# A change to a kernel

A Trainium2 kernel in raw Bass. Each change is traced through the code before it is run; then its result is given, and at the end why.

## The inputs

From the reference program:

~~~python
D_MODEL = 1024
BATCH = 1
SEQ = 512
DEPTH = 2
GRID_W = 64
CTX_LEN = 256
CHUNK = 128
A_HEADS = 4
A_HEAD_DIM = 128
A_W = A_HEADS * A_HEAD_DIM
B_GROUPS = 4
B_GROUP_DIM = 128
B_W = B_GROUPS * B_GROUP_DIM
AB_IN = 3 * A_W + 2 * B_W
AB_OUT = A_W + B_W
C_HEADS = 16
C_KV_HEADS = 4
C_GROUP = C_HEADS // C_KV_HEADS
C_HEAD_DIM = 64
C_Q_W = C_HEADS * C_HEAD_DIM
C_KV_W = C_KV_HEADS * C_HEAD_DIM
C_IN = 2 * C_Q_W + 2 * C_KV_W
WINDOW = 128
Q_BLOCK = 128
ROPE_BASE = 10000.0
NORM_EPS = 1e-6
NEG_INF = -1e30
N_EVEN = (DEPTH + 1) // 2
N_ODD = DEPTH // 2
DEPTH_2 = 1
N_META = 16
SSD_HEAD_DIM = 64
SSD_INNER = D_MODEL
SSD_HEADS = SSD_INNER // SSD_HEAD_DIM
SSD_GROUPS = 2
SSD_STATE = 128
SSD_CONV = 4
SB_HEAD_DIM = 64
SB_WIDTH = D_MODEL
SB_HEADS = SB_WIDTH // SB_HEAD_DIM
MIX_WIDTH = SSD_INNER + SB_WIDTH
D_FF = 256 * ((8 * D_MODEL // 3 + 255) // 256)
FFN_CONV = 3
EPS = 1e-6
XBC_WIDTH = SSD_INNER + 2 * SSD_GROUPS * SSD_STATE
OFF_Z = 0
OFF_XBC = OFF_Z + SSD_INNER
def setup_inputs(seed=0):
    out = dict(first_inputs(seed))
    for name, value in second_inputs(seed + 1).items():
        if name != "x":
            out[name + "_2"] = value
    return out
def setup_inputs(seed=0):
    import zlib
    import numpy as np
    out = dict(_drawn_inputs(seed))
    spreads = {}
    factors = {'ctx': 2.9,
     'norm_g': 5.743,
     'v_norm_g': 8.0,
     'spatial_b': 8.0,
     'sink_logit': 8.0,
     'ssd_conv_b_2': 6.845,
     'ffn_conv_b_2': 8.0}
    for name, (base, spread) in spreads.items():
        noise = np.random.default_rng([zlib.crc32(name.encode()), seed]).standard_normal(out[name].shape)
        drawn = base * np.exp(spread * noise) if base else spread * noise
        out[name] = __import__('jax').numpy.asarray(drawn.astype(out[name].dtype))
    for name, factor in factors.items():
        out[name] = (out[name] * factor).astype(out[name].dtype)
    return out
~~~

## The kernel

This version passes the check below. Parts that the changes do not touch are left out, as marked.

~~~python
from contextlib import ExitStack
import numpy as np
import concourse.bass as bass
from concourse import mybir
ALU = mybir.AluOpType
ACT = mybir.ActivationFunctionType
AX = mybir.AxisListType
F32 = mybir.dt.float32
F32R = mybir.dt.float32r
P = 128
D = 1024
KC = D // P
S = 512
CTX = 256
META = 16
SX = S + CTX
T2 = META + S
PAD = P - META
TP = PAD + T2
# ... lines 20 to 23 left out
NEG = -1e30
# ... lines 25 to 27 left out
HEAD = 64
ATT_SCALE = HEAD ** -0.5
ROPE_BASE = 10000.0
XBC = 1536
# ... lines 32 to 37 stand in the diff
STREAM = [("uv", 8, 1), ("ga", 4, 1), ("xb", 4, 1), ("gb", 4, 1), ("wo_ab", 8, 1),
          ("q", 8, 1), ("kv", 4, 1), ("gc", 8, 1), ("wo_c", 8, 1),
          ("z", 8, 1), ("xbc", 12, 1), ("dt", 1, 1), ("sb", 24, 1),
          ("wo_2", 16, 2), ("up", 44, 1), ("down", 16, 2)]
SLAB0, BLOCK0, SLABS, PER = {}, {}, {}, {}
# ... lines 43 to 51 left out
VEC_ROWS = (120, 102, 66)
OP_DONE = {"l0": 8, "y0": 16, "l1": 24, "y1": 32, "pre": 40, "ssd": 48, "sbn": 56, "ffn": 64}
class Steps:
    def __init__(self, eng, sem):
        self.eng, self.sem, self.n, self.i, self.per = eng, sem, 0, None, 0
# ... lines 57 to 64 stand in the diff
        assert self.n - self.at == self.per, (self.n - self.at, self.per)
        self.n = self.at + count * self.per
        self.i = None
def shape_constants():
    r = np.arange(P)
    ident = np.eye(P)
    tri = (r[:, None] <= r[None, :]) * 1.0
    at_or_after = np.where(r[None, :] >= r[:, None], 0.0, NEG)
    at_or_before = np.where(r[None, :] <= r[:, None], 0.0, NEG)
    before = np.where(r[None, :] < r[:, None], 0.0, NEG)
# ... lines 75 to 89 left out
    first, n = {}, 0
    for name, v in parts.items():
        first[name] = n
        n += v.shape[1]
    return np.ascontiguousarray(np.concatenate(list(parts.values()), 1).astype(np.float32)), first
CONST_FIRST = shape_constants()[1]
def two_blocks(nc, x, c, ctx, c_ctx, norm_g, ada_w, ada_b, w_in_ab, v_norm_g, spatial_w, spatial_b,
# ... lines 97 to 101 left out
    with stack:
# ... lines 103 to 105 left out
        def size(shape):
            return (int(np.prod(shape[1:])) * 4 + 31) // 32 * 32
# ... lines 108 to 115 left out
        cols = sb("cols", [P, 3, P])
        mod = sb("mod", [P, 48, 2])
        modg = sb("modg", [P, 2, 2, KC])
        ident = sb("ident", [P, P])
        tri = sb("tri", [P, P])
        at_or_after = sb("at_or_after", [P, P])
        at_or_before = sb("at_or_before", [P, P])
        before = sb("before", [P, P])
        before_meta = sb("before_meta", [P, META])
        ones = sb("ones", [P, P])
# ... lines 126 to 129 left out
        cond = sb("cond", [P, KC, 2])
# ... lines 131 to 139 left out
        stage0 = cursor[0]
        def plan(*items, start=None):
            at_ = stage0 if start is None else start
            made = []
            for name, shape, *dt in items:
                made.append(at(name, shape, at_, *dt))
                at_ += size(shape)
            assert at_ <= nc.sbuf_usable_end, (items[-1][0], at_, nc.sbuf_usable_end)
            return made
# ... lines 149 to 155 stand in the diff
            ("vt", [P, SX // P, S]), ("pq", [P, SX // P, 2 * P]), start=layer0)
# ... lines 157 to 171 stand in the diff
                                     ("zs", [P, KC, TP]), ("xbc", [P, XC + 1, TP]))
        mixer = stage0 + 2 * size([P, KC, T2]) + size([P, KC, TP]) + size([P, XC + 1, TP])
        y_hi, y_lo = plan(("y_hi", [P, 2 * KC, T2], F32R), ("y_lo", [P, 2 * KC, T2], F32R))
        (xst, b_tok, xdt, xdd, seg, cexp, prev, conv, dt_t, dt_k, adt, acs, dec, dtm, ysb) = plan(
# ... lines 176 to 195 left out
        ps = stack.enter_context(nc.psum_tensor("ps", [P, 8 * 512], F32))
        def bank(b, n=1):
            return ps[:, 512 * b:512 * (b + n)]
        gemm_ps = [bank(0, 2), bank(2, 2)]
        pair_ps = [bank(4, 2), bank(6, 2)]
# ... lines 201 to 207 stand in the diff
            conv_in conv_done dt_e dt_l dt_ready chunk_in chunk_turned chunk_scaled chunk_b chunk_acs dec_in dec_ready
            chunk_e seg_ready seg_e ssd_operands ssd_y ssd_state ssd_used
            sb_evac sb_vt sb_v sb_scores sb_in sb_l sb_d sb_wr sb_wt sb_wc sb_o sb_y
# ... lines 211 to 217 stand in the diff
        SMALL = 16 * 7
# ... lines 219 to 224 stand in the diff
            last = BLOCK0[name] + SLABS[name] // PER[name]
            eng.wait_ge(s_evac[0], 1 + (last + 1) // 2)
            eng.wait_ge(s_evac[1], 1 + last // 2)
# ... lines 228 to 246 left out
        def norm_sources(name, k):
            if name in ("l0", "l1"):
                layer = int(name[1])
# ... lines 250 to 253 left out
            src, gain = {"pre": (xT[:, k, :], "mix_pre"), "ssd": (zs[:, k, PAD:TP], "ssd_norm"),
# ... lines 255 to 305 left out
        def _(sp):
            for tile, rows in ((0, [(norm_g, "norm_g"), (ada_b, "ada_b"), (c, "c"), (c_ctx, "c_ctx"),
                                    (final_g, "final_g"), (mix_pre_g_2, "mix_pre"), (ssd_norm_g_2, "ssd_norm"),
                                    (sb_norm_g_2, "sb_norm"), (mix_post_g_2, "mix_post")]),
# ... lines 310 to 341 stand in the diff
                         allow_slow_non_contiguous=True).then_inc(s["small_in"], 16)
            d_by_half = ssd_d_2.rearrange("(k h) -> h k", h=2)
            for h in range(2):
                sp.dma_start(skip[HEAD * h:HEAD * h + HEAD, :], d_by_half[h].partition_broadcast(HEAD),
# ... lines 346 to 382 stand in the diff
            stream("z", plain(w_in_2, 0))
            stream("xbc", plain(w_in_2, OFF_XBC))
            stream("dt", lambda i, j: cols_of(w_in_2)[:, :, OFF_DT:OFF_DT + P])
            g0 = SLAB0["sb"]
            with sp.Fori(0, 4) as i:
                for j in range(6):
                    sp.wait_ge(s["split"], g0 + j - 1 + 6 * i)
                    c0 = (OFF_Q, OFF_K, OFF_V)[j % 3] + (j // 3) * P
                    sp.dma_start(raw[:, (g0 + j) % 2, :, :], cols_of(w_in_2)[:, :, bass.ds(i * 2 * P + c0, P)])\
                      .then_inc(s_raw[(g0 + j) % 2], 16)
            wo2 = w_out_2.rearrange("(h k p) n -> p h k n", h=2, p=P)
            g0 = SLAB0["wo_2"]
            with sp.Fori(0, KC) as i:
                for h in range(2):
                    sp.wait_ge(s["split"], g0 + h - 1 + 2 * i)
                    sp.dma_start(raw[:, (g0 + h) % 2, :, :], wo2[:, h, :, bass.ds(i * P, P)])\
                      .then_inc(s_raw[(g0 + h) % 2], 16)
            g0 = SLAB0["up"]
            with sp.Fori(0, FC) as i:
                for h in range(2):
                    sp.wait_ge(s["split"], g0 + h - 1 + 2 * i)
                    sp.dma_start(raw[:, (g0 + h) % 2, :, :], cols_of(w_up_2)[:, :, bass.ds(i * P + h * FF, P)])\
                      .then_inc(s_raw[(g0 + h) % 2], 16)
            wd = w_down_2.rearrange("(h k p) n -> p h k n", h=2, p=P)
            g0 = SLAB0["down"]
            sp.wait_ge(s["slab_done"], g0)
            for h in range(2):
                sp.dma_start(raw_d[:, h, :, :], wd[:, h, :, 0:P]).then_inc(s_rawd[h], 16)
            with sp.Fori(1, KC) as i:
                for h in range(2):
                    sp.wait_ge(s["split"], g0 + h - 1 + 2 * i)
                    sp.dma_start(raw_d[:, h, :, :], wd[:, h, :, bass.ds(i * P, P)]).then_inc(s_rawd[h], 16)
            for t in range(S // P):
                sp.wait_ge(s["out_ready"], t + 1)
                sp.dma_start(out[t * P:(t + 1) * P, :], y_out[:, t, :]).then_inc(s["stored"], 16)
            sp.wait_ge(s["stored"], 16 * (S // P))
        @block.gpsimd
        def _(pool):
            steps = Steps(pool, s["pool_steps"])
            nc.gpsimd.memset(ones[:, :], 1.0).then_inc(s["fill_ready"], 1)
            nc.gpsimd.memset(zeros[:, :], 0.0).then_inc(s["fill_ready"], 1)
            nc.gpsimd.memset(eps[:, :], EPS).then_inc(s["fill_ready"], 1)
            def split(r, hi, lo):
                pool.sem_inc(s["slab_taken"], 1)
                steps(nc.gpsimd.tensor_scalar(hi, r, 1.0, 0.0, ALU.mult, ALU.add))
                steps.wait()
                nc.gpsimd.tensor_tensor(lo, r, hi.bitcast(F32), ALU.subtract).then_inc(s["split"], 1)
            def slab(i, j, before_it):
                pool.wait_ge(s_raw[j], 16 * i + 16)
                if before_it:
                    pool.wait_ge(s["slab_done"], 2 * i + j - 1)
# ... lines 434 to 445 left out
            g0 = SLAB0["down"]
            pool.wait_ge(s["slab_done"], g0)
# ... lines 448 to 450 left out
            with pool.Fori(1, KC) as i:
                steps.begin(i - 1, 2)
                for j in range(2):
                    pool.wait_ge(s_rawd[j], 16 * i + 16)
                    pool.wait_ge(s["slab_done"], g0 + 2 * i + j - 1)
# ... lines 456 to 458 left out
        def _(act):
            steps = Steps(act, s["act_steps"])
            def norm_squares(name):
# ... lines 462 to 470 left out
                nc.scalar.activation(stat[:, 0:len(tiles)], pair_ps[1][:, 0:len(tiles)], ACT.Sqrt,
                                     bias=eps[:, 0:1], scale=1.0 / D).then_inc(s["std"], 1)
# ... lines 473 to 484 left out
            def evacuate(name, dst, src, func, scale=1.0):
                n, b0 = SLABS[name] // PER[name], BLOCK0[name]
                u = 2 if n % 2 == 0 else 1
                if n == 1:
                    act.wait_ge(s["slab_done"], block_done(name, 1))
                    nc.scalar.activation(dst(0), src(gemm_ps[b0 % 2]), func).then_inc(s_evac[b0 % 2], 1)
                    return
                with act.Fori(0, n // u) as i:
                    for j in range(u):
                        act.wait_ge(s["slab_done"], block_done(name, j + 1) + u * PER[name] * i)
                        nc.scalar.activation(dst(i * u + j), src(gemm_ps[(b0 + j) % 2]), func)\
# ... lines 496 to 510 stand in the diff
                return ps_[:, 0:SX].unsqueeze(1)
            def zdst(b0):
                return lambda b: zT[:, bass.ds(b + b0, 1), :]
# ... lines 514 to 526 left out
            for k in range(KC):
                if k == 0:
                    act.wait_ge(s["ya_ready"], 4)
                    act.wait_ge(s["slab_done"], SLAB0["wo_ab"])
                if k >= 4:
                    act.wait_ge(s["yb_ready"], k - 3)
                nc.scalar.copy(op_hi[:, k, :], y0_chunk(k)).then_inc(s["op_hi"], 1)
# ... lines 534 to 606 left out
            g0 = SLAB0["sb"]
            def take(m, kind, done):
                act.wait_ge(s["slab_done"], done)
                dst, scale = ((qs, ATT_SCALE), (ks, 1.0), (vs, 1.0))[kind]
# ... lines 611 to 660 left out
            g0, b0 = SLAB0["up"], BLOCK0["up"]
            with act.Fori(0, FC) as i:
                act.wait_ge(s["slab_done"], g0 + 1 + 2 * i)
                act.wait_ge(s["ffn_used"], i + 1)
                nc.scalar.copy(two(gp[:, 2:2 + T2]), seg2(gemm_ps[b0 % 2])).then_inc(s_evac[b0 % 2], 1)
# ... lines 666 to 668 left out
                nc.scalar.copy(f_hi[:, bass.ds(i, 1), :], fgl[:, :].unsqueeze(1)).then_inc(s["ffn_hi"], 1)
# ... lines 670 to 674 left out
        def _(dve):
            steps = Steps(dve, s["dve_steps"])
            def norm_rstd(name):
                k0, tiles, _, _, _ = NORMS[name]
                dve.wait_ge(s["std"], k0 + 1)
                nc.vector.reciprocal(rstd[:, 0:len(tiles)], stat[:, 0:len(tiles)]).then_inc(s["rstd"], 1)
                dve.wait_ge(s["rstd_rows"], k0 + 1)
            def norm_operand(name):
# ... lines 683 to 685 left out
                for k in range(KC + 1):
                    if k < KC:
                        if k >= 3:
                            dve.wait_ge(s["op_ready"], hi0 + k - 2)
# ... lines 690 to 693 left out
                    if k >= 1:
                        dve.wait_ge(s["op_hi"], hi0 + k)
                        for _, c0, n, _, shift in norm_sources(name, k - 1):
                            o, h = lo[:, c + k - 1, c0:c0 + n], hi[:, c + k - 1, c0:c0 + n].bitcast(F32)
                            a = hp[:, (k - 1) % 3, c0:c0 + n]
                            if shift is None:
                                ins = nc.vector.tensor_tensor(o, a, h, ALU.subtract)
# ... lines 701 to 710 stand in the diff
            for k in range(0, KC, 2):
                dve.wait_ge(s["x_turned"], KC + k // 2 + 1)
                nc.vector.tensor_copy(ctxT[:, k:k + 2, :].rearrange("p k n -> p (k n)"),
                                      bank(k // 2 % 4)[:, :]).then_inc(s["x_ready"], 1)
# ... lines 715 to 736 stand in the diff
                if t:
                    dve.wait_ge(s["v_ready"], t)
# ... lines 739 to 741 left out
                dve.wait_ge(s["v_std"], t + 1)
                steps(nc.vector.reciprocal(mv[:, 3:4], mv[:, 2:3]))
# ... lines 744 to 749 stand in the diff
                nt = SX // P
                steps(nc.vector.scalar_tensor_tensor(
# ... lines 752 to 757 left out
                nc.vector.tensor_tensor(zT[:, h, :], zT[:, h, :], zT[:, 8 + h, :], ALU.mult).then_inc(s["ya_ready"], 1)
            for g in range(4):
# ... lines 760 to 762 left out
                nc.vector.scalar_tensor_tensor(zT[:, 12 + g, S:SX], f_ps[:, S:SX], float(np.sqrt(S / CTX)),
                                               zT[:, 16 + g, S:SX], ALU.mult, ALU.mult).then_inc(s["yb_ready"], 1)
            for k in range(KC):
                dve.wait_ge(s["op_hi"], OP_DONE["l0"] + k + 1)
# ... lines 767 to 769 left out
                nc.vector.tensor_tensor(op_lo[:, k, :], y0_chunk(k), op_hi[:, k, :].bitcast(F32), ALU.subtract)\
                  .then_inc(s["op_ready"], 1)
            def add_gated(name, layer, with_ctx):
                b0 = BLOCK0[name]
                with dve.Fori(0, KC // 2) as i:
                    for j in range(2):
                        dve.wait_ge(s["slab_done"], block_done(name, j + 1) + 2 * i)
# ... lines 777 to 781 left out
                        if with_ctx:
                            c_k = ctxT[:, bass.ds(2 * i + j, 1), :]
                            ins = nc.vector.scalar_tensor_tensor(c_k, o[:, S:SX].unsqueeze(1), gate[:, 0, 1:2], c_k,
                                                                 ALU.mult, ALU.add)
                        ins.then_inc(s_evac[(b0 + j) % 2], 1)
            add_gated("wo_ab", 0, True)
# ... lines 788 to 793 stand in the diff
            all_evacuated(dve, "q")
            with dve.Fori(0, KC) as i:
                steps.begin(i, 5)
# ... lines 797 to 817 left out
            for h in range(4):
                for half in range(2):
                    a = HEAD * (h % 2)
                    steps(nc.vector.tensor_copy(k_dup[HEAD * half:HEAD * half + HEAD, h, :],
                                                kv_t[a:a + HEAD, h // 2, :]))
            dve.wait_ge(s["vtok_turned"], 1)
            steps(nc.vector.tensor_copy(v_tok[:, :, :],
# ... lines 825 to 830 stand in the diff
            with dve.Fori(0, 4) as i:
                steps.begin(i, per)
# ... lines 833 to 837 left out
                dve.sem_inc(s["att_in"], 1)
                for u in range(nu + 1):
# ... lines 840 to 856 left out
                    if u >= 1:
# ... lines 858 to 864 left out
                        nc.vector.tensor_scalar(p_sb[:, v, 0:CTX + w], p_sb[:, v, 0:CTX + w], sm[:, v, 5:6], None,
                                                ALU.mult).then_inc(s["probs"], 1)
# ... lines 867 to 873 left out
            for k in range(KC):
                dve.wait_ge(s["op_hi"], OP_DONE["l1"] + k + 1)
                if k == 0:
                    dve.wait_ge(s["att_o"], 8)
                nc.vector.tensor_tensor(op_lo[:, k, 0:S], g_t[:, k, :], op_hi[:, k, 0:S].bitcast(F32), ALU.subtract)\
                  .then_inc(s["op_ready"], 1)
# ... lines 880 to 882 left out
            for k in range(KC):
                src, c0, n, gain, _ = norm_sources("final", k)[0]
# ... lines 885 to 1041 left out
            def add_normed(name, done):
                _, _, _, _, hp = NORMS[name]
                norm_rstd(name)
                for k in range(KC):
                    src, c0, n, gain, _ = norm_sources(name, k)[0]
# ... lines 1047 to 1059 left out
            g0, b0 = SLAB0["up"], BLOCK0["up"]
            with dve.Fori(0, FC) as i:
# ... lines 1062 to 1082 left out
                nc.vector.tensor_tensor(f_lo[:, bass.ds(i, 1), :], fgl[:, :].unsqueeze(1),
                                        f_hi[:, bass.ds(i, 1), :].bitcast(F32), ALU.subtract)\
                  .then_inc(s["op_ready"], 1)
# ... lines 1086 to 1092 left out
        def _(pe):
            mm = nc.tensor.matmul
            def norm_sums(name):
# ... lines 1096 to 1105 left out
                pe.sem_inc(s["ssq"], 1)
# ... lines 1107 to 1111 left out
            def products(o, hi, lo, w_h, w_l, kn, k0, segs, first, last, slab_end=True):
# ... lines 1113 to 1120 left out
                if slab_end:
                    ins.then_inc(s["slab_done"], 1)
            def gemm(name, hi, lo, segs, ring=(w_hi, w_lo), kn=KC):
                per, g0, b0 = PER[name], SLAB0[name], BLOCK0[name]
                n = SLABS[name] // per
                u = 2 if n % 2 == 0 else 1
                def body(i):
                    for jb in range(u):
                        b = b0 + jb
                        pe.wait_ge(s_evac[b % 2], 1 + b // 2 + (i if u == 2 else 0))
                        for h in range(per):
                            j = jb * per + h
                            slot = (g0 + j) % 2 if kn == KC else j % 2
                            pe.wait_ge(s["split"], g0 + j + 1 + u * per * i)
                            products(gemm_ps[b % 2], hi, lo, ring[0][:, slot, :, :], ring[1][:, slot, :, :], kn,
                                     h * kn, segs, h == 0, h == per - 1)
                if n == 1:
                    body(0)
# ... lines 1139 to 1148 stand in the diff
                    pe.wait_ge(s["x_ready"], k - 3)
                for t in range(S // P):
                    ins = nc.tensor.transpose(bank(k % 4)[:, t * P:(t + 1) * P], x_in[:, t, k * P:(k + 1) * P],
                                              ident[:, :])
                ins.then_inc(s["x_turned"], 1)
            for k in range(0, KC, 2):
                pe.wait_ge(s["x_ready"], 5 + k // 2)
# ... lines 1156 to 1160 left out
            pe.wait_ge(s["x_ready"], 9)
            for k in range(KC):
# ... lines 1163 to 1188 stand in the diff
                    pe.wait_ge(s["v_ready"], t - 1)
                for h in range(4):
# ... lines 1191 to 1197 stand in the diff
                    pe.wait_ge(s["ya_ready"], h - 1)
                for t in range(SX // P):
                    ins = mm(pair_ps[h % 2][:, t * P:(t + 1) * P], vt[:, t, h * P:(h + 1) * P], swT[:, h, :],
# ... lines 1201 to 1224 left out
            pe.wait_ge(s["op_ready"], OP_DONE["y0"])
            gemm("wo_ab", op_hi, op_lo, SEG_XC)
            norm_sums("l1")
            pe.wait_ge(s["op_ready"], OP_DONE["l1"])
# ... lines 1229 to 1232 left out
            for t in range(SX // P):
                for k in range(2):
# ... lines 1235 to 1241 stand in the diff
            with pe.Fori(0, 4) as i:
                pe.wait_ge(s["att_in"], i + 1)
# ... lines 1244 to 1274 left out
            pe.wait_ge(s["op_ready"], OP_DONE["y1"])
# ... lines 1276 to 1278 left out
            pe.wait_ge(s["op_ready"], OP_DONE["pre"])
# ... lines 1280 to 1313 left out
            g0 = SLAB0["sb"]
# ... lines 1315 to 1334 left out
            def sb_iteration(i, last):
                chunk = 0
                for u in range(SBN + 2):
# ... lines 1338 to 1363 left out
                    if u % len(SBU) == 0 and u < SBN:
                        m = u // len(SBU)
                        pe.wait_ge(s["sb_evac"], 3 * m + 3 + 6 * i)
                        for t in range(NT):
                            n, c0 = (META, 0) if t == 0 else (P, META + (t - 1) * P)
# ... lines 1369 to 1375 left out
                    if 1 <= u <= SBN:
# ... lines 1377 to 1381 left out
                        for t in range(blk + 1):
                            n, c0 = (META, 0) if t == 0 else (P, META + (t - 1) * P)
# ... lines 1384 to 1457 left out
    args.append(nc.dram_tensor("consts", arrays["consts"].shape, F32, kind="ExternalInput").ap())
# ... lines 1459 to 1461 left out
~~~

## The check

Each version is built for the chip and then run in the instruction-level simulator with its race detector on. The run must end, and the outputs must be finite and agree with the reference within bounds. A version can fail by a data race, a semaphore race, a deadlock, NaN or inf, wrong values, a read of memory that it has not written, or a refusal by the build. The simulator fills memory that was never written with NaN and refuses most reads of bytes that still belong to an earlier tile.

## Change 1, to the kernel above

~~~diff
--- before.py
+++ after.py
@@ -32,6 +32,9 @@
 XC = XBC // P
 OFF_XBC, OFF_DT = 1024, 2560
 OFF_Q, OFF_K, OFF_V = 2576, 3600, 4624
+ADA_FIRST = 4
+ADA_RING = 4
+ADA_L0, ADA_L1 = 28, 4
 ATT_BUFS = 4
 SB_BUFS = 3
 DK = 11
@@ -57,8 +60,9 @@
     def __call__(self, ins):
         self.n += 1
         ins.then_inc(self.sem, 1)
-    def wait(self):
-        self.eng.wait_ge(self.sem, self.n if self.i is None else self.n + self.i * self.per)
+    def wait(self, but=0):
+        n = self.n - but
+        self.eng.wait_ge(self.sem, n if self.i is None else n + self.i * self.per)
     def begin(self, i, per):
         self.i, self.per, self.at = i, per, self.n
     def end(self, count):
@@ -149,7 +153,6 @@
         ctxT, op_hi, op_lo = plan(("ctxT", [P, KC, CTX]), ("op_hi", [P, KC, SX], F32R),
                                   ("op_lo", [P, KC, SX], F32R))
         layer0 = stage0 + size([P, KC, CTX]) + 2 * size([P, KC, SX])
-        ada_ring, = plan(("ada_ring", [P, 8, KC, P]), start=stage0 + size([P, KC, CTX]))
         zT, dft_ch, dft_seq, sw, swT, s_bias, vt, pq = plan(
             ("zT", [P, 20, SX]), ("dft_ch", [P, 2 * P]), ("dft_seq", [P, S // P, 2, S]),
             ("sw", [P, 4, P]), ("swT", [P, 4, P]), ("s_bias", [P, 4, P]),
@@ -157,15 +160,25 @@
         x_in, ctx_in, meta_in, vec_in = plan(
             ("x_in", [P, S // P, D]), ("ctx_in", [P, CTX // P, D]), ("meta_in", [META, D]),
             ("vec_in", [P, 3, P]), start=layer0)
+        ada_first, m_rows, sq0, hp0 = plan(
+            ("ada_first", [P, ADA_FIRST - 1, KC, 4 * P]), ("m_rows", [2, ADA_FIRST * 4 * P]), ("sq0", [P, 2, SX]),
+            ("hp0", [P, 3, SX]),
+            start=layer0 + sum(size(s) for s in ([P, S // P, D], [P, CTX // P, D], [META, D], [P, 3, P])))
+        ada_ring, = plan(("ada_ring", [P, ADA_RING, KC, P]), start=layer0 + size([P, 20, SX]))
+        ada_acc, = plan(("ada_acc", [P, ADA_L0, 2, P]), start=(nc.sbuf_usable_end - size([P, ADA_L0, 2, P])) // 32 * 32)
         tail0 = layer0 + sum(size(s) for s in ([P, 20, SX], [P, 2 * P], [P, S // P, 2, S], [P, 4, P],
                                                [P, 4, P], [P, 4, P]))
-        sq0, hp0 = plan(("sq0", [P, 2, SX]), ("hp0", [P, 3, SX]), start=tail0)
         gmlp, = plan(("gmlp", [P, SX]), start=tail0 + size([P, SX // P, S]))
         q_t, kv_t, g_t, k_dup, v_tok, cos, sin, q_st, rot, k_st, v_st, p_sb, pT = plan(
             ("q_t", [P, KC, S]), ("kv_t", [P, 4, SX]), ("g_t", [P, KC, S]), ("k_dup", [P, 4, SX]),
             ("v_tok", [P, SX // P, CTX]), ("cos", [P, S]), ("sin", [P, S]), ("q_st", [P, 2, S]),
             ("rot", [P, 2, S]), ("k_st", [P, SX]), ("v_st", [P, SX // P, HEAD]),
             ("p_sb", [P, ATT_BUFS, 640]), ("pT", [P, 2, 640]), start=layer0)
+        ada_ring1, ada_acc1 = plan(
+            ("ada_ring1", [P, ADA_RING, KC, P]), ("ada_acc1", [P, ADA_L1, 2, P]),
+            start=layer0 + sum(size(s) for s in (
+                [P, KC, S], [P, 4, SX], [P, KC, S], [P, 4, SX], [P, SX // P, CTX], [P, S], [P, S], [P, 2, S],
+                [P, 2, S], [P, SX], [P, SX // P, HEAD])))
         sq1, hp1 = plan(("sq1", [P, 2, SX]), ("hp1", [P, 3, SX]),
                         start=layer0 + 2 * size([P, KC, S]) + size([P, 4, SX]))
         xn_hi, xn_lo, zs, xbc = plan(("xn_hi", [P, KC, T2], F32R), ("xn_lo", [P, KC, T2], F32R),
@@ -201,7 +214,7 @@
         def sem(name):
             return stack.enter_context(nc.semaphore(name))
         names = """vec_in x_in consts_in small_in vec_turned cols_ready cond_ready x_turned x_ready
-            ada_used mod_ready fill_ready raw0 raw1 rawd0 rawd1 split slab_done evac0 evac1 slab_taken
+            vec2_in ada_rows rows_taken rows_turned ada1_in ada_acc ada_sums mod_ready mod1_ready gate1_ready fill_ready raw0 raw1 rawd0 rawd1 split slab_done evac0 evac1 slab_taken
             sq sq_used ssq std rstd rstd_rows hp op_hi op_ready norm_done
             v_turned v_stat v_std v_ready sw_turned sw_ready spatial ya_ready ch_dft pq_ready seq_dft yb_ready
             rope_ready vtok_turned vtok_ready att_in scores nmax exps probs p_turned p_copied att_out att_o
@@ -211,7 +224,8 @@
             gate_conv gelu ffn_f ffn_hi ffn_used out_turned out_ready stored
             pe_gate act_steps dve_steps pool_steps""".split()
         s = {n: sem("s_" + n) for n in names}
-        s_ada_in = [sem(f"s_ada_in{j}") for j in range(8)]
+        s_ada_first = [sem(f"s_ada_first{j}") for j in range(ADA_FIRST)]
+        s_ada_in = [sem(f"s_ada_in{j}") for j in range(ADA_RING)]
         s_raw = [s["raw0"], s["raw1"]]
         s_rawd = [s["rawd0"], s["rawd1"]]
         s_evac = [s["evac0"], s["evac1"]]
@@ -219,6 +233,8 @@
         def col(name, k, n=1):
             i = COL[name] + k
             return cols[:, i // P, i % P:i % P + n]
+        def ada_rows_at(j):
+            return bank(7 if j % 2 == 0 else 3)[0:2, :]
         def block_done(name, n):
             return SLAB0[name] + n * PER[name]
         def all_evacuated(eng, name):
@@ -310,32 +326,29 @@
                                (1, [(ssd_conv_w_2, "conv_w"), (ssd_conv_b_2, "conv_b"), (ffn_conv_b_2, "ffn_b"),
                                     (ffn_pre_g_2, "ffn_pre"), (ffn_post_g_2, "ffn_post"), (v_norm_g, "v_norm")]),
                                (2, [(ffn_conv_w_2, "ffn_w")])):
+                if tile == 1:
+                    sp.dma_start(ident[:, :], consts[:, 0:P]).then_inc(s["consts_in"], 16)
+                    ada0 = ada_w[0].rearrange("(k p) n -> p k n", p=P)
+                    def ada_slab(j):
+                        sp.dma_start(ada_first[:, j % 3, :, :], ada0[:, :, j * 4 * P:(j + 1) * 4 * P])\
+                          .then_inc(s_ada_first[j], 16)
+                    ada_slab(0)
+                    sp.dma_start(x_in[:, :, :], x.rearrange("(t p) d -> p t d", p=P)).then_inc(s["x_in"], 16)
+                    sp.dma_start(ctx_in[:, :, :], ctx.rearrange("(t p) d -> p t d", p=P)).then_inc(s["x_in"], 16)
+                    sp.dma_start(meta_in[:, :], meta_tokens_2).then_inc(s["x_in"], 16)
+                    ada_slab(1)
+                    ada_slab(2)
+                    sp.wait_ge(s["ada_rows"], 1)
+                    ada_slab(3)
                 for src, name in rows:
                     n = src.shape[0] // P
                     r = COL[name] - P * tile
                     flat = src.rearrange("(k p) -> k p", p=P)
-                    sp.dma_start(vec_in[r:r + n, tile, :], flat).then_inc(s["vec_in"], 16)
-            for name, dst in (("ident", ident), ("tri", tri), ("at_or_after", at_or_after),
+                    sp.dma_start(vec_in[r:r + n, tile, :], flat).then_inc(s["vec2_in" if tile else "vec_in"], 16)
+            for name, dst in (("tri", tri), ("at_or_after", at_or_after),
                               ("at_or_before", at_or_before), ("before", before), ("before_meta", before_meta)):
                 f = CONST_FIRST[name]
                 sp.dma_start(dst[:, :], consts[:, f:f + dst.shape[1]]).then_inc(s["consts_in"], 16)
-            sp.dma_start(x_in[:, :, :], x.rearrange("(t p) d -> p t d", p=P)).then_inc(s["x_in"], 16)
-            sp.dma_start(ctx_in[:, :, :], ctx.rearrange("(t p) d -> p t d", p=P)).then_inc(s["x_in"], 16)
-            sp.dma_start(meta_in[:, :], meta_tokens_2).then_inc(s["x_in"], 16)
-            ada = [ada_w[layer].rearrange("(k p) n -> p k n", p=P) for layer in range(2)]
-            for layer in range(2):
-                with sp.Fori(0, 3) as i:
-                    for j in range(8):
-                        sp.wait_ge(s["ada_used"], 24 * layer + 8 * i + j + 1)
-                        sp.dma_start(ada_ring[:, j, :, :], ada[layer][:, :, bass.ds(i * 1024 + j * P, P)])\
-                          .then_inc(s_ada_in[j], 16)
-            f = CONST_FIRST["dft_ch"]
-            sp.dma_start(dft_ch[:, :], consts[:, f:f + 2 * P]).then_inc(s["small_in"], 16)
-            f = CONST_FIRST["dft_seq"]
-            sp.dma_start(dft_seq[:, :, :, :].rearrange("p a b n -> p (a b n)"),
-                         consts[:, f:f + 2 * S * S // P]).then_inc(s["small_in"], 16)
-            sp.dma_start(sw[:, :, :], spatial_w.rearrange("h q p -> q h p")).then_inc(s["small_in"], 16)
-            sp.dma_start(s_bias[:, :, :], spatial_b.partition_broadcast(P)).then_inc(s["small_in"], 16)
             sp.dma_start(sink[:, :], sink_logit.partition_broadcast(P)).then_inc(s["small_in"], 16)
             sp.dma_start(a_log[:, :], ssd_a_log_2.partition_broadcast(P)).then_inc(s["small_in"], 16)
             sp.dma_start(dt_bias[0:16, 0:1], ssd_dt_bias_2.rearrange("(h o) -> h o", o=1),
@@ -346,37 +359,60 @@
                              allow_slow_non_contiguous=True).then_inc(s["consts_in"], 16)
             def cols_of(w):
                 return w.rearrange("(k p) n -> p k n", p=P)
-            def stream(name, src):
+            def stream(name, src, begin=0, end=None, beside=None):
                 u = 2 if SLABS[name] % 2 == 0 else 1
                 g0 = SLAB0[name]
                 def load(i, j):
                     if not (isinstance(i, int) and g0 + j + u * i < 2):
                         sp.wait_ge(s["split"], g0 + j - 1 + u * i)
                     sp.dma_start(raw[:, (g0 + j) % 2, :, :], src(i, j)).then_inc(s_raw[(g0 + j) % 2], 16)
-                first = 0
-                if g0 == 0:
-                    load(0, 0)
-                    load(0, 1)
-                    first = 1
-                if SLABS[name] // u - first == 1:
-                    for j in range(u):
-                        load(first, j)
-                    return
-                with sp.Fori(first, SLABS[name] // u) as i:
+                def step(i):
                     for j in range(u):
                         load(i, j)
+                    if beside:
+                        beside(i)
+                end = SLABS[name] // u if end is None else end
+                if end - begin == 1:
+                    step(begin)
+                    return
+                with sp.Fori(begin, end) as i:
+                    step(i)
             def plain(w, c0):
                 return lambda i, j: cols_of(w)[:, :, bass.ds(i * 2 * P + (j * P + c0), P)]
-            stream("uv", plain(w_in_ab, 0))
-            stream("ga", plain(w_in_ab, 1024))
-            stream("xb", plain(w_in_ab, 1536))
+            def ada_beside(layer, c0, it0, ring, dma_sems):
+                w = ada_w[layer].rearrange("(k p) n -> p k n", p=P)
+                def load(i):
+                    for j in range(ADA_RING):
+                        sp.wait_ge(s["ada_acc"], ADA_RING * it0 + j + 1 + ADA_RING * i)
+                        sp.dma_start(ring[:, j, :, :], w[:, :, bass.ds(i * ADA_RING * P + (c0 + j * P), P)])\
+                          .then_inc(dma_sems[j], 16)
+                return load
+            stream("uv", plain(w_in_ab, 0), 0, 1)
+            sp.wait_ge(s["mod_ready"], 1)
+            stream("uv", plain(w_in_ab, 0), 1, 3, ada_beside(0, 2 * D - ADA_RING * P, -1, ada_ring, s_ada_in))
+            stream("uv", plain(w_in_ab, 0), 3, 4, ada_beside(1, -3 * ADA_RING * P, -1, ada_ring, s_ada_in))
+            stream("ga", plain(w_in_ab, 1024), beside=ada_beside(1, ADA_RING * P, 3, ada_ring, s_ada_in))
+            stream("xb", plain(w_in_ab, 1536), beside=ada_beside(1, 3 * ADA_RING * P, 5, ada_ring, s_ada_in))
             stream("gb", plain(w_in_ab, 2048))
+            sp.wait_ge(s["ada_acc"], ADA_RING + ADA_L0)
+            f = CONST_FIRST["dft_ch"]
+            sp.dma_start(dft_ch[:, :], consts[:, f:f + 2 * P]).then_inc(s["small_in"], 16)
+            f = CONST_FIRST["dft_seq"]
+            sp.dma_start(dft_seq[:, :, :, :].rearrange("p a b n -> p (a b n)"),
+                         consts[:, f:f + 2 * S * S // P]).then_inc(s["small_in"], 16)
+            sp.wait_ge(s["ada_sums"], 1)
+            sp.dma_start(sw[:, :, :], spatial_w.rearrange("h q p -> q h p")).then_inc(s["small_in"], 16)
+            sp.dma_start(s_bias[:, :, :], spatial_b.partition_broadcast(P)).then_inc(s["small_in"], 16)
             stream("wo_ab", plain(w_out_ab, 0))
-            sp.wait_ge(s["op_ready"], OP_DONE["l1"])
+            def second_layer(i):
+                sp.wait_ge(s["op_ready"], OP_DONE["l1"])
+                w = ada_w[1].rearrange("(k p) n -> p k n", p=P)
+                sp.dma_start(ada_ring1[:, bass.ds(i, 1), :, :].rearrange("p a k n -> p (a k) n"),
+                             w[:, :, bass.ds(i * P + (ADA_L0 - KC) * P, P)]).then_inc(s["ada1_in"], 16)
+            stream("q", plain(w_in_c, 0), beside=second_layer)
             for name, dst in (("cos", cos), ("sin", sin)):
                 f = CONST_FIRST[name]
                 sp.dma_start(dst[:, :], consts[:, f:f + S]).then_inc(s["consts_in"], 16)
-            stream("q", plain(w_in_c, 0))
             stream("kv", plain(w_in_c, 1024))
             stream("gc", plain(w_in_c, 1536))
             stream("wo_c", plain(w_out_c, 0))
@@ -496,15 +532,21 @@
                           .then_inc(s_evac[(b0 + j) % 2], 1)
             act.sem_inc(s_evac[0], 1)
             act.sem_inc(s_evac[1], 1)
-            act.sem_inc(s["ada_used"], 8)
+            act.sem_inc(s["ada_acc"], ADA_RING)
             act.sem_inc(s["conv_done"], 2)
             act.sem_inc(s["sb_y"], 1)
-            act.wait_ge(s["cols_ready"], 3)
+            act.wait_ge(s["cols_ready"], 1)
             for k, name in enumerate(("c", "c_ctx")):
                 nc.scalar.activation(cond[:, :, k], col(name, 0, KC), ACT.Silu).then_inc(s["cond_ready"], 1)
+            def take_rows(j):
+                act.wait_ge(s["ada_rows"], j + 1)
+                nc.scalar.copy(m_rows[:, j * 4 * P:(j + 1) * 4 * P], ada_rows_at(j)).then_inc(s["rows_taken"], 1)
+            take_rows(0)
             act.wait_ge(s["x_ready"], 13)
             act.wait_ge(s["fill_ready"], 3)
             norm_squares("l0")
+            for j in range(1, ADA_FIRST):
+                take_rows(j)
             act.wait_ge(s["mod_ready"], 1)
             norm_hi("l0")
             def wide(ps_):
@@ -701,10 +743,11 @@
                             else:
                                 ins = nc.vector.scalar_tensor_tensor(o, a, shift, h, ALU.add, ALU.subtract)
                         ins.then_inc(s["op_ready"], 1)
-            for v in range(3):
-                dve.wait_ge(s["vec_turned"], v + 1)
+            def take_cols(v, src):
+                dve.wait_ge(s["vec_turned"], 3 if v else 1)
                 r = VEC_ROWS[v]
-                nc.vector.tensor_copy(cols[:, v, 0:r], bank(4 + v)[:, 0:r]).then_inc(s["cols_ready"], 1)
+                nc.vector.tensor_copy(cols[:, v, 0:r], src[:, 0:r]).then_inc(s["cols_ready"], 1)
+            take_cols(0, bank(0))
             for k in range(KC):
                 dve.wait_ge(s["x_turned"], k + 1)
                 nc.vector.tensor_copy(lat(k), bank(k % 4)[:, :]).then_inc(s["x_ready"], 1)
@@ -715,22 +758,47 @@
             dve.wait_ge(s["x_turned"], 13)
             nc.vector.tensor_copy(xT[:, :, 0:META], bank(0)[:, 0:KC * META].rearrange("p (k n) -> p k n", k=KC))\
               .then_inc(s["x_ready"], 1)
-            dve.wait_ge(s["ada_used"], 8 + 48)
-            steps(nc.vector.tensor_tensor(mod[:, :, :], bank(7)[:, 0:96].rearrange("p (n c) -> p n c", c=2),
-                                          col("ada_b", 0, 48).unsqueeze(2).to_broadcast([P, 48, 2]), ALU.add))
-            steps.wait()
-            for layer in range(2):
+            norm_rstd("l0")
+            def modulation(n0, n, src):
+                steps(nc.vector.tensor_tensor(mod[:, n0:n0 + n, :], src.rearrange("p (n c) -> p n c", c=2),
+                                              col("ada_b", n0, n).unsqueeze(2).to_broadcast([P, n, 2]), ALU.add))
+                steps.wait()
+            def norm_gain(layer):
                 for k in range(2):
-                    ins = nc.vector.scalar_tensor_tensor(
+                    steps(nc.vector.scalar_tensor_tensor(
                         modg[:, layer, k, :], mod[:, 24 * layer + KC:24 * layer + 2 * KC, k], 1.0,
-                        col("norm_g", KC * layer, KC), ALU.add, ALU.mult)
-                    steps(ins)
-            steps.wait()
+                        col("norm_g", KC * layer, KC), ALU.add, ALU.mult))
+                steps.wait()
+            dve.wait_ge(s["rows_turned"], 1)
+            modulation(0, 2 * KC, bank(2)[:, 0:4 * KC])
+            norm_gain(0)
             dve.sem_inc(s["mod_ready"], 1)
-            norm_rstd("l0")
             norm_operand("l0")
-            dve.wait_ge(s["sw_turned"], 1)
-            nc.vector.tensor_copy(swT[:, :, :].rearrange("p h q -> p (h q)"), bank(7)[:, :]).then_inc(s["sw_ready"], 1)
+            for v in range(1, 3):
+                take_cols(v, bank(7)[:, (v - 1) * P:v * P])
+            def ada_products(w, acc):
+                for k in range(KC):
+                    for c_ in range(2):
+                        if k:
+                            steps.wait(but=1)
+                            steps(nc.vector.scalar_tensor_tensor(acc(c_), w[:, k, :], cond[:, k, c_:c_ + 1], acc(c_),
+                                                                 ALU.mult, ALU.add))
+                        else:
+                            steps(nc.vector.tensor_scalar(acc(c_), w[:, k, :], cond[:, k, c_:c_ + 1], None,
+                                                          ALU.mult))
+                steps.wait()
+                dve.sem_inc(s["ada_acc"], 1)
+            with dve.Fori(0, ADA_L0 // ADA_RING) as i:
+                steps.begin(i, ADA_RING * 2 * KC)
+                for j in range(ADA_RING):
+                    dve.wait_ge(s_ada_in[j], 16 + 16 * i)
+                    ada_products(ada_ring[:, j, :, :],
+                                 lambda c_: ada_acc[:, bass.ds(ADA_RING * i + j, 1), c_, :])
+                steps.end(ADA_L0 // ADA_RING)
+            dve.wait_ge(s["ada_sums"], 1)
+            modulation(2 * KC, ADA_L0, bank(6)[:, 0:2 * ADA_L0])
+            norm_gain(1)
+            dve.sem_inc(s["mod1_ready"], 1)
             for t in range(SX // P):
                 dve.wait_ge(s["v_turned"], t + 1)
                 v_ps = bank(4 + t % 2)[:, :]
@@ -744,6 +812,8 @@
                 steps.wait()
                 nc.vector.tensor_scalar(vt[:, t, :], v_ps, mv[:, 0:1], mv[:, 3:4], ALU.subtract, ALU.mult)\
                   .then_inc(s["v_ready"], 1)
+            dve.wait_ge(s["sw_turned"], 1)
+            nc.vector.tensor_copy(swT[:, :, :].rearrange("p h q -> p (h q)"), bank(7)[:, :]).then_inc(s["sw_ready"], 1)
             dve.wait_ge(s["small_in"], SMALL)
             for h in range(4):
                 dve.wait_ge(s["spatial"], h + 1)
@@ -788,6 +858,9 @@
             all_evacuated(dve, "wo_ab")
             norm_rstd("l1")
             norm_operand("l1")
+            for j in range(ADA_L1):
+                dve.wait_ge(s["ada1_in"], 16 * ADA_L1)
+                ada_products(ada_ring1[:, j, :, :], lambda c_: ada_acc1[:, j, c_, :])
             steps(nc.vector.tensor_scalar(neg_sink[:, :], sink[:, :], -1.0, None, ALU.mult))
             HALF_SWAP = [p ^ 16 for p in range(32)]
             dve.wait_ge(s["consts_in"], 16 * 10)
@@ -825,6 +898,9 @@
                                         bank(4, 3).rearrange("p (t n) -> p t n", t=SX // P)))
             steps.wait()
             dve.sem_inc(s["vtok_ready"], 1)
+            dve.wait_ge(s["ada_sums"], 2)
+            modulation(2 * KC + ADA_L0, ADA_L1, bank(7)[:, 0:2 * ADA_L1])
+            dve.sem_inc(s["gate1_ready"], 1)
             all_evacuated(dve, "gc")
             nu = len(UNITS)
             per = 3 + sum(1 + (n > 0) + (n < 3) for _, n, _ in UNITS) + 2 * nu
@@ -1139,10 +1215,22 @@
                 else:
                     with pe.Fori(0, n // u) as i:
                         body(i)
-            pe.wait_ge(s["vec_in"], 16 * 16)
-            pe.wait_ge(s["consts_in"], 16 * 6)
-            for v, r in enumerate(VEC_ROWS):
-                nc.tensor.transpose(bank(4 + v)[:, 0:r], vec_in[0:r, v, :], ident[0:r, 0:r]).then_inc(s["vec_turned"], 1)
+            def turn_cols(v, o):
+                r = VEC_ROWS[v]
+                nc.tensor.transpose(o[:, 0:r], vec_in[0:r, v, :], ident[0:r, 0:r]).then_inc(s["vec_turned"], 1)
+            pe.wait_ge(s["vec_in"], 16 * 9)
+            pe.wait_ge(s["consts_in"], 16)
+            turn_cols(0, bank(0))
+            def ada_rows(j):
+                pe.wait_ge(s_ada_first[j], 16)
+                if j >= 2:
+                    pe.wait_ge(s["rows_taken"], j - 1)
+                for k in range(KC):
+                    ins = mm(ada_rows_at(j), cond[:, k, :], ada_first[:, j % 3, k, :], start=(k == 0),
+                             stop=(k == KC - 1))
+                ins.then_inc(s["ada_rows"], 1)
+            pe.wait_ge(s["cond_ready"], 2)
+            ada_rows(0)
             pe.wait_ge(s["x_in"], 16 * 3)
             for k in range(KC):
                 if k >= 4:
@@ -1163,26 +1251,31 @@
                 ins = nc.tensor.transpose(bank(0)[:, k * META:(k + 1) * META], meta_in[:, k * P:(k + 1) * P],
                                           ident[0:META, 0:META])
             ins.then_inc(s["x_turned"], 1)
-            pe.wait_ge(s["cond_ready"], 2)
-            with pe.Fori(0, 6) as i:
-                for j in range(8):
-                    pe.wait_ge(s_ada_in[j], 16 * i + 16)
-                    for k in range(KC):
-                        ins = mm(bank(7)[:, bass.ds(16 * i + 2 * j, 2)], ada_ring[:, j, k, :], cond[:, k, :],
-                                 start=(k == 0), stop=(k == KC - 1))
-                    ins.then_inc(s["ada_used"], 1)
-            pe.wait_ge(s["mod_ready"], 1)
+            pe.wait_ge(s["x_ready"], 13)
+            ada_rows(1)
             pe.wait_ge(s["fill_ready"], 3)
             norm_sums("l0")
+            ada_rows(2)
+            ada_rows(3)
+            pe.wait_ge(s["rows_taken"], ADA_FIRST)
+            for n in range(2 * KC):
+                ins = nc.tensor.transpose(bank(2)[:, 2 * n:2 * n + 2], m_rows[:, n * P:(n + 1) * P], ident[0:2, 0:2])
+            ins.then_inc(s["rows_turned"], 1)
+            pe.wait_ge(s["vec2_in"], 16 * 7)
+            for v in range(1, 3):
+                turn_cols(v, bank(7)[:, (v - 1) * P:v * P])
+            pe.wait_ge(s["mod_ready"], 1)
             pe.wait_ge(s["op_ready"], OP_DONE["l0"])
             gemm("uv", op_hi, op_lo, SEG_XC)
             gemm("ga", op_hi, op_lo, SEG_XC)
             gemm("xb", op_hi, op_lo, SEG_XC)
             gemm("gb", op_hi, op_lo, SEG_XC)
-            pe.wait_ge(s["small_in"], SMALL)
-            for h in range(4):
-                ins = nc.tensor.transpose(bank(7)[:, h * P:(h + 1) * P], sw[:, h, :], ident[:, :])
-            ins.then_inc(s["sw_turned"], 1)
+            pe.wait_ge(s["ada_acc"], ADA_RING + ADA_L0)
+            for a in range(ADA_L0):
+                for c_ in range(2):
+                    ins = mm(bank(6)[:, 2 * a + c_:2 * a + c_ + 1], ada_acc[:, a, c_, :], ones[:, 0:1], start=True,
+                             stop=True)
+            ins.then_inc(s["ada_sums"], 1)
             all_evacuated(pe, "gb")
             for t in range(SX // P):
                 if t >= 2:
@@ -1191,7 +1284,13 @@
                     ins = nc.tensor.transpose(bank(4 + t % 2)[:, h * P:(h + 1) * P],
                                               zT[:, 4 + h, t * P:(t + 1) * P], ident[:, :])
                 ins.then_inc(s["v_turned"], 1)
+            pe.wait_ge(s["small_in"], SMALL)
+            pe.wait_ge(s["cols_ready"], 3)
+            for h in range(4):
+                ins = nc.tensor.transpose(bank(7)[:, h * P:(h + 1) * P], sw[:, h, :], ident[:, :])
+            ins.then_inc(s["sw_turned"], 1)
             pe.wait_ge(s["v_ready"], SX // P)
+            pe.wait_ge(s["mod1_ready"], 1)
             pe.wait_ge(s["sw_ready"], 1)
             for h in range(4):
                 if h >= 2:
@@ -1235,7 +1334,14 @@
                     a = 4 * 512 + t * CTX + k * P
                     ins = nc.tensor.transpose(ps[:, a:a + P], kv_t[:, 2 + k, t * P:(t + 1) * P], ident[:, :])
             ins.then_inc(s["vtok_turned"], 1)
+            pe.wait_ge(s["ada_acc"], ADA_RING + ADA_L0 + ADA_L1)
+            for a in range(ADA_L1):
+                for c_ in range(2):
+                    ins = mm(bank(7)[:, 2 * a + c_:2 * a + c_ + 1], ada_acc1[:, a, c_, :], ones[:, 0:1], start=True,
+                             stop=True)
+            ins.then_inc(s["ada_sums"], 1)
             pe.wait_ge(s["vtok_ready"], 1)
+            pe.wait_ge(s["gate1_ready"], 1)
             all_evacuated(pe, "gc")
             nu = len(UNITS)
             pe.sem_inc(s["att_out"], nu)
~~~

### Trace

1. The diff, hunk by hunk.
- Constants: ADA_FIRST 4, ADA_RING 4, ADA_L0 28, ADA_L1 4. `Steps.wait(but)` may wait for all but the newest.
- Plans: `ada_first`, `m_rows`, moved `sq0`/`hp0`, `ada_ring` after zT, `ada_acc` at the top of SBUF, `ada_ring1`/`ada_acc1` in layer 1.
- Semaphores: nine names added and `ada_used` removed; four `s_ada_first`, four `s_ada_in`. `ada_rows_at` uses banks 7 and 3.
- SP: ident and ada slabs early, `vec2_in` split off, ada loads beside uv/ga/xb/q, and dft, sw, s_bias, cos and sin later.
- ACT: `cols_ready` 1, `take_rows`. DVE: `take_cols`, `modulation`, `norm_gain`, `ada_products`, swT copy moved. PE: `turn_cols`, `ada_rows`, row transposes, column sums in banks 6 and 7.

2. DMA counts. Tile 0 has 9 rows, and PE waits `16 * 9`. Tiles 1 and 2 have 6+1, and `vec2_in` waits `16 * 7`. `small_in` gets sink, a_log, dt_bias, dft_ch, dft_seq, sw and s_bias: 7, equal to SMALL. `consts_in` gets ident, five constants, two skip loads, cos and sin: 10, equal to DVE's `16 * 10`. Could `wait_ge(s["consts_in"], 16)` be met by pieces of other loads? The next increment on it (`tri`) is issued after `sp.wait_ge(s["ada_rows"], 1)`, which PE raises only after that wait. It has one meaning.

3. Start-up. PE turns vec tile 0 into bank 0, DVE copies (`cols_ready` 1), ACT makes cond, and PE waits `cond_ready` 2 before the x transposes reuse bank 0. `ada_rows(0)` writes `[2, 512]` in bank 7: cond `[128, 2]` against `[128, 512]`, one bank. Slab 3 reuses slot 0 after `ada_rows` 1. `ada_rows(1)` writes bank 3 after `x_ready` 13 (8+4+1), so DVE has left that bank. j=2 waits `rows_taken` 1, j=3 waits 2. ACT takes rows 1 to 3 after `norm_squares("l0")`; PE finishes rows 1 before `norm_sums`, and rows 3 need only take 1.
 Does the norm wait on DVE while DVE waits on rows? `norm_rstd("l0")` now stands before `wait_ge(s["rows_turned"], 1)`, so PE gets rstd first. No cycle. The bank for the rstd rows is in omitted lines; the sums are read from `pair_ps[1]`, columns 0 to 5 of bank 6.

4. Transposes of `m_rows` `[2, 128]` with `ident[0:2, 0:2]` fill columns 0 to 31 of bank 2, n = 0..15. `modulation(0, 16, bank(2)[:, 0:32])` matches. `mod_ready` follows the read, and gemm (banks 0 to 3) waits for it. Vec tiles 1 and 2 go to bank 7 after `rows_taken` 4; the sw transposes into bank 7 wait for `cols_ready` 3.

5. Memory, offsets from layer0. Inputs are 0..30208, ada_first 30208..79360, m_rows ..87552, sq0 ..93696, hp0 ..102912. zT is 0..61440, ada_ring 61440..77824, dft_ch/dft_seq 61440..78848, sw/swT/s_bias ..84992, vt ..97280, pq ..103424. The new chain ends 512 bytes below pq, which already fitted. ada_ring overwrites ada_first after `mod_ready`, which follows every PE read of it. dft loads follow `ada_acc` 32, so ring reads are done.
 ada_acc is 28672 bytes below the usable end. Over hp0 and m_rows it is written after `norm_operand("l0")` and `rows_turned`; `norm_operand` waits for every `op_hi`, so ACT's reads are done. sw and vt come after `ada_sums` 1. Does it reach down into dft_seq, which does not wait for the sums? stage0 and the end are in omitted lines; the bound from pq allows either, so this stays open.

6. Ring loads. ACT presets `ada_acc` to 4 in one increment. uv i=1: wait -4+j+1+4 = j+1, column 512+1536 = 2048. uv i=2: wait 5..8, column 2560. uv i=3, layer 1: wait 9..12, column 0. ga: waits 13..20, columns 512 and 1024. xb: waits 21..28, columns 1536 and 2048. That is 7 trips, 28 chunks, mod 16..43. DVE waits `16 + 16 * i` per slot, and each slot has at most one load in flight. Wait 5 needs ACT's 4 and DVE's first increment, so the two incrementing engines leave no ambiguity.

7. DVE recurrence. k0c0, k0c1, then `wait(but=1)` covers k0c0 before k1c0, and the next covers k0c1 before k1c1. The Trainium skill's Vector page says DRAIN does not make a same-engine read-after-write safe; these semaphore waits supply it. Per trip 4·16 = 64 steps, equal to `ADA_RING * 2 * KC`, and `steps.end(7)` agrees. `steps.wait()` precedes each `sem_inc(s["ada_acc"], 1)`.
 Is the operand shape legal? `ada_acc[:, bass.ds(..., 1), c_, :]` has shape `[P, 1, P]` while `w[:, k, :]` is `[P, P]`. Other lines add `unsqueeze(1)` in such cases. Element counts agree and the hardware patterns are equal after the size-1 dimension; whether a builder check compares ranks is not shown. This is a real residual risk of a refusal.

8. Deadlock around the streams. uv step 0 has no split wait, then `mod_ready` comes without any uv data. Later `ada_acc` waits depend on DVE, which in its ring loop waits, besides its own steps, only for ring loads. PE and ACT run the gemms without DVE after op l0. After gb, SP waits 32, then `ada_sums` 1; PE reaches it with gb loaded. PE turns v before waiting SMALL, and DVE's swT copy stands after the v loop. `mod1_ready` is raised before that loop. No cycle.

9. Sums. PE waits 4+28 and multiplies `ada_acc[:, a, c_, :]` by `ones[:, 0:1]` into bank 6 columns 0..55, each with start and stop. By the Trainium skill's PSUM page start clears bits, not data, so earlier columns stay. `modulation(16, 28, bank(6)[:, 0:56])` reads them after `ada_sums` 1; bank 6 is reused by the spatial products after `mod1_ready`.

10. Second layer. q has 8/2 = 4 trips; columns (20+i)·128 end at 3072, giving mod 44..47. ada_ring1 lies at 80384..96768, ada_acc1 ..100864, over vt, pq and s_bias among others, all consumed before `op_ready` l1, which each load waits for. hp1/sq1 start at 45056 and end at 60416, apart from it. DVE waits all 64 of `ada1_in`, so sharing one semaphore is harmless. Would cos/sin arriving after q block q? PE and ACT run q without DVE; SP finishes its four trips and then issues cos and sin. p_sb, from 80384, and pT are used in attention after DVE has read the ring. PE sums in bank 7 beside vtok in banks 4 to 6, after 36, and attention waits `gate1_ready`.

11. Weighing. Counts, columns, banks and orders close. The riskiest new access is the DVE write of ada_acc over hp0, m_rows and sq0, closed against the other engines by `wait_ge(s["rows_turned"], 1)` and `norm_operand("l0")`'s op_hi waits. Open remain the rank of `acc(c_)` and the low end of ada_acc against dft_seq, neither shown as a fault. The forecast is that the version passes.

Verdict before the run: it passes the check (chance of passing: 73 in 100).

### Result

The version passed the check.

## Why change 1 passed

A near version failed with a data race:

~~~text
PsumBankConflict: PSUM bank conflict (core 0): DVE READ(ps) and the earlier PE WRITE(ps) both use PSUM bank 7, partitions 0-31, and nothing orders them: the earlier instruction is PE instruction #162 and engine DVE is only synchronized with PE instructions through #161.
Prior Instruction I-4994 :  PE Matmult out=[dt.float32@ps_set+3712:[[4096, 128], [1, 66]]] in=[dt.float32@ident_56_set:[[128, 66], [1, 66]], dt.float32@vec_in_91_set+256:[[384, 66], [1, 128]]] start_tensor_calc=True stop_tensor_calc=True is_transpose=True tile_size=(128, 128) tile_position=(0, 0)  update:S[s_vec_turned]++1
[cut]
~~~

From that version to this one (the hunks that bear on the fault; 7 others are left out):

~~~diff
--- before.py
+++ after.py
@@ -744,5 +745,5 @@
                         ins.then_inc(s["op_ready"], 1)
             def take_cols(v, src):
-                dve.wait_ge(s["vec_turned"], v + 1)
+                dve.wait_ge(s["vec_turned"], 3 if v else 1)
                 r = VEC_ROWS[v]
                 nc.vector.tensor_copy(cols[:, v, 0:r], src[:, 0:r]).then_inc(s["cols_ready"], 1)
~~~

The weakest place is bank 7 during start-up. `turn_cols(v, bank(7)[:, (v - 1) * P:v * P])` now sends vec tiles 1 and 2 to disjoint columns of one bank. Before the change `bank(4 + v)` gave each tile its own bank, so a wait of `v + 1` was enough.

`dve.wait_ge(s["vec_turned"], 3 if v else 1)` holds DVE until both transposes have completed.

The near version waited `v + 1`. For v=1 that is 2, met after tile 1 while PE may still be writing tile 2. The message fits: `ps_set+3712` is 7·512 + 128, the output is 66 columns wide (the last of `VEC_ROWS`), and DVE is synchronized only through #161 while the write is #162. The DVE instruction is cut off, so the reader is likely the copy in `take_cols(1, ...)`.

The deciding rule stands in the message and in the Trainium skill's PSUM page: two engines must be ordered per bank and quadrant, even on disjoint columns. On a chip, by that page, the overlap raises `PSUM_COLLISION` and can corrupt the read (not run).

On either side, `rows_taken` 4 precedes these transposes, and `cols_ready` 3 precedes the sw transposes into bank 7.

The trace in hindsight. The forecast was right. Steps 3, 4 and 6 to 10 carried it, and their counts recompute. The gap is in step 4: it orders bank 7 before and after the vec transposes but never tests DVE's read of tile 1 against PE's write of tile 2. The line `3 if v else 1` goes unquoted, and step 11 names the `ada_acc` write as riskiest instead.

The result settles step 7's rank doubt: the build accepted `acc(c_)` beside `w[:, k, :]`. Step 5's doubt about `ada_acc` reaching down to dft_seq rested on left-out values of stage0 and the usable end; the run reported no such race. Step 3 left the bank of the rstd rows to omitted lines.

To carry over. When a change packs results that had separate PSUM banks into the same quadrant of one bank, check that the first read by another engine waits for the last write into that bank and quadrant, or that each later write waits for that read; a wait for the write of its own columns alone is not enough.
